# Rounded high halves of the weight chunks in the middle of the projection phase: produced by casting DMAs on the GpSimd queue instead of ScalarE copies

A Trainium2 kernel in raw Bass, reviewed for correctness before it was run.

## The reference

~~~python
import math
import jax, jax.numpy as jnp
from jax import lax
import numpy as np
D_MODEL = 1024
BATCH = 1
SEQ = 512
DEPTH = 1
EPS = 1e-6
CONV_CH = 512
CONV_K = 31
N_HEADS = 8
HEAD_DIM = 64
ATT_W = N_HEADS * HEAD_DIM
N_IDX_HEADS = 4
IDX_DIM = 64
TOPK_MAX = 256
Q_BLOCK = 128
NUM_BUCKETS = 32
MAX_DISTANCE = 128
SSM_HEADS = 8
SSM_HEAD_DIM = 64
SSM_INNER = SSM_HEADS * SSM_HEAD_DIM
SSM_GROUPS = 2
SSM_STATE = 128
SSM_CONV_K = 4
SSM_XBC = SSM_INNER + 2 * SSM_GROUPS * SSM_STATE
CHUNK = 128
D_MIX = CONV_CH + ATT_W + SSM_INNER
COL_SIZES = [CONV_CH, CONV_CH,
             ATT_W, ATT_W, ATT_W,
             N_IDX_HEADS * IDX_DIM, IDX_DIM, N_IDX_HEADS,
             SSM_INNER, SSM_XBC, SSM_HEADS]
SPLITS = [int(v) for v in np.cumsum(COL_SIZES)[:-1]]
D_IN = int(sum(COL_SIZES))
D_FF = 2816
FFN_CONV_K = 3
kernel_name = "hybrid_conv_dsa_ssd_block"
def rms_norm(x, g):
    xf = x.astype(jnp.float32)
    y = xf * lax.rsqrt(jnp.mean(xf * xf, axis=-1, keepdims=True) + EPS)
    return (y * g.astype(jnp.float32)).astype(x.dtype)
def layer_norm(x, g, b):
    xf = x.astype(jnp.float32)
    mu = jnp.mean(xf, axis=-1, keepdims=True)
    var = jnp.mean(jnp.square(xf - mu), axis=-1, keepdims=True)
    y = (xf - mu) * lax.rsqrt(var + EPS)
    return (y * g.astype(jnp.float32) + b.astype(jnp.float32)).astype(x.dtype)
def causal_dwconv(u, w, b):
    k_w, c = w.shape
    y = lax.conv_general_dilated(
        u, w[:, None, :].astype(u.dtype), window_strides=(1,), padding=[(k_w - 1, 0)],
        dimension_numbers=("NWC", "WIO", "NWC"), feature_group_count=c)
    return y + b.astype(u.dtype)
def t5_bucket(rel):
    n = jnp.maximum(rel, 0)
    max_exact = NUM_BUCKETS // 2
    nf = jnp.maximum(n, 1).astype(jnp.float32)
    large = max_exact + (jnp.log(nf / max_exact) / math.log(MAX_DISTANCE / max_exact)
                         * (NUM_BUCKETS - max_exact)).astype(jnp.int32)
    large = jnp.minimum(large, NUM_BUCKETS - 1)
    return jnp.where(n < max_exact, n, large)
def sparse_attention(q, k, v, iq, ik, iw, rel_bias):
    bsz, s_len = q.shape[0], q.shape[1]
    topk = min(TOPK_MAX, s_len // 4)
    n_blocks = s_len // Q_BLOCK
    s_pos = jnp.arange(s_len)
    def block(i):
        q0 = i * Q_BLOCK
        qb = lax.dynamic_slice_in_dim(q, q0, Q_BLOCK, 1)
        iqb = lax.dynamic_slice_in_dim(iq, q0, Q_BLOCK, 1)
        iwb = lax.dynamic_slice_in_dim(iw, q0, Q_BLOCK, 1)
        t_pos = q0 + jnp.arange(Q_BLOCK)
        dots = jnp.einsum("bqhd,bsd->bqsh", iqb, ik) * (IDX_DIM ** -0.5)
        score = jnp.einsum("bqsh,bqh->bqs", jax.nn.relu(dots), iwb) * (N_IDX_HEADS ** -0.5)
        causal = s_pos[None, :] <= t_pos[:, None]
        score = jnp.where(causal[None], score.astype(jnp.float32), -jnp.inf)
        _, idx = lax.top_k(score, topk)
        kg = jax.vmap(lambda kk, ii: kk[ii])(k, idx)
        vg = jax.vmap(lambda vv, ii: vv[ii])(v, idx)
        logits = jnp.einsum("bqhd,bqkhd->bqhk", qb, kg).astype(jnp.float32) * (HEAD_DIM ** -0.5)
        rel = t_pos[None, :, None] - idx
        bias = rel_bias[t5_bucket(rel)].astype(jnp.float32)
        logits = logits + jnp.transpose(bias, (0, 1, 3, 2))
        logits = jnp.where((rel >= 0)[:, :, None, :], logits, -jnp.inf)
        p = jax.nn.softmax(logits, axis=-1).astype(v.dtype)
        return jnp.einsum("bqhk,bqkhd->bqhd", p, vg)
    out = lax.map(block, jnp.arange(n_blocks))
    return jnp.transpose(out, (1, 0, 2, 3, 4)).reshape(bsz, s_len, ATT_W)
def ssd_scan(xh, dt, a, bm, cm):
    bsz, s_len, n_h, p_dim = xh.shape
    n_c = s_len // CHUNK
    rep = n_h // SSM_GROUPS
    bh = jnp.repeat(bm, rep, axis=2).reshape(bsz, n_c, CHUNK, n_h, SSM_STATE)
    ch = jnp.repeat(cm, rep, axis=2).reshape(bsz, n_c, CHUNK, n_h, SSM_STATE)
    xd = (xh.astype(jnp.float32) * dt[..., None]).reshape(bsz, n_c, CHUNK, n_h, p_dim)
    cs = jnp.cumsum((dt * a).reshape(bsz, n_c, CHUNK, n_h), axis=2)
    seg = cs[:, :, :, None, :] - cs[:, :, None, :, :]
    tri = jnp.tril(jnp.ones((CHUNK, CHUNK), dtype=bool))
    decay_ls = jnp.exp(jnp.where(tri[None, None, :, :, None], seg, -jnp.inf))
    scores = jnp.einsum("bclhn,bcshn->bclsh", ch, bh).astype(jnp.float32) * decay_ls
    y_diag = jnp.einsum("bclsh,bcshp->bclhp", scores, xd)
    decay_end = jnp.exp(cs[:, :, -1:, :] - cs)
    states = jnp.einsum("bclhn,bclh,bclhp->bchpn", bh.astype(jnp.float32), decay_end, xd)
    chunk_decay = jnp.exp(cs[:, :, -1, :])
    def step(h, inp):
        st, dec = inp
        return h * dec[:, :, None, None] + st, h
    h0 = jnp.zeros((bsz, n_h, p_dim, SSM_STATE), jnp.float32)
    _, prev = lax.scan(step, h0, (jnp.moveaxis(states, 1, 0), jnp.moveaxis(chunk_decay, 1, 0)))
    prev = jnp.moveaxis(prev, 0, 1)
    y_off = jnp.einsum("bclhn,bchpn,bclh->bclhp", ch.astype(jnp.float32), prev, jnp.exp(cs))
    return (y_diag + y_off).reshape(bsz, s_len, n_h, p_dim)
def setup_inputs(seed: int = 0) -> dict:
    key = jax.random.key(seed)
    ks = jax.random.split(key, 24)
    f32 = jnp.float32
    nrm = lambda k, shape, scale: jax.random.normal(k, shape, f32) * scale
    gain = lambda k, shape: 1.0 + 0.05 * jax.random.normal(k, shape, f32)
    dt0 = jnp.exp(jax.random.uniform(ks[14], (DEPTH, SSM_HEADS), f32, math.log(1e-3), math.log(1e-1)))
    return {
        "x": jax.random.normal(ks[0], (BATCH, SEQ, D_MODEL), f32),
        "rel_bias": nrm(ks[1], (NUM_BUCKETS, N_HEADS), 0.1),
        "norm_mix_g": gain(ks[2], (DEPTH, D_MODEL)),
        "w_in": nrm(ks[3], (DEPTH, D_MODEL, D_IN), D_MODEL ** -0.5),
        "conv_dw_w": nrm(ks[4], (DEPTH, CONV_K, CONV_CH), CONV_K ** -0.5),
        "conv_dw_b": nrm(ks[5], (DEPTH, CONV_CH), 0.02),
        "conv_ln_g": gain(ks[6], (DEPTH, CONV_CH)),
        "conv_ln_b": nrm(ks[7], (DEPTH, CONV_CH), 0.02),
        "q_norm_g": gain(ks[8], (DEPTH, HEAD_DIM)),
        "k_norm_g": gain(ks[9], (DEPTH, HEAD_DIM)),
        "ssm_conv_w": nrm(ks[10], (DEPTH, SSM_CONV_K, SSM_XBC), SSM_CONV_K ** -0.5),
        "ssm_conv_b": nrm(ks[11], (DEPTH, SSM_XBC), 0.02),
        "dt_bias": dt0 + jnp.log(-jnp.expm1(-dt0)),
        "a_log": jnp.log(jax.random.uniform(ks[12], (DEPTH, SSM_HEADS), f32, 1.0, 16.0)),
        "d_skip": gain(ks[13], (DEPTH, SSM_HEADS)),
        "ssm_norm_g": gain(ks[15], (DEPTH, SSM_INNER)),
        "w_out": nrm(ks[16], (DEPTH, D_MIX, D_MODEL), D_MIX ** -0.5),
        "norm_ffn_g": gain(ks[17], (DEPTH, D_MODEL)),
        "w_up": nrm(ks[18], (DEPTH, D_MODEL, 2 * D_FF), D_MODEL ** -0.5),
        "ffn_conv_w": nrm(ks[19], (DEPTH, FFN_CONV_K, 2 * D_FF), FFN_CONV_K ** -0.5),
        "ffn_conv_b": nrm(ks[20], (DEPTH, 2 * D_FF), 0.02),
        "w_down": nrm(ks[21], (DEPTH, D_FF, D_MODEL), D_FF ** -0.5),
    }
def reference(x, rel_bias, norm_mix_g, w_in, conv_dw_w, conv_dw_b, conv_ln_g, conv_ln_b,
              q_norm_g, k_norm_g, ssm_conv_w, ssm_conv_b, dt_bias, a_log, d_skip, ssm_norm_g,
              w_out, norm_ffn_g, w_up, ffn_conv_w, ffn_conv_b, w_down):
    bsz, s_len, _ = x.shape
    for i in range(DEPTH):
        h = rms_norm(x, norm_mix_g[i])
        proj = h @ w_in[i]
        ca, cg, q, k, v, iq, ik, iw, z, xbc, dt = jnp.split(proj, SPLITS, axis=-1)
        u = ca * jax.nn.sigmoid(cg)
        u = causal_dwconv(u, conv_dw_w[i], conv_dw_b[i])
        u = jax.nn.silu(layer_norm(u, conv_ln_g[i], conv_ln_b[i]))
        qh = rms_norm(q.reshape(bsz, s_len, N_HEADS, HEAD_DIM), q_norm_g[i])
        kh = rms_norm(k.reshape(bsz, s_len, N_HEADS, HEAD_DIM), k_norm_g[i])
        vh = v.reshape(bsz, s_len, N_HEADS, HEAD_DIM)
        att = sparse_attention(qh, kh, vh,
                               iq.reshape(bsz, s_len, N_IDX_HEADS, IDX_DIM), ik, iw, rel_bias)
        xbc = jax.nn.silu(causal_dwconv(xbc, ssm_conv_w[i], ssm_conv_b[i]))
        xs, bm, cm = jnp.split(xbc, [SSM_INNER, SSM_INNER + SSM_GROUPS * SSM_STATE], axis=-1)
        xs_h = xs.reshape(bsz, s_len, SSM_HEADS, SSM_HEAD_DIM)
        dtf = jax.nn.softplus(dt.astype(jnp.float32) + dt_bias[i].astype(jnp.float32))
        a = -jnp.exp(a_log[i].astype(jnp.float32))
        y = ssd_scan(xs_h, dtf, a,
                     bm.reshape(bsz, s_len, SSM_GROUPS, SSM_STATE),
                     cm.reshape(bsz, s_len, SSM_GROUPS, SSM_STATE))
        y = (y + d_skip[i].astype(jnp.float32)[:, None] * xs_h.astype(jnp.float32)).astype(x.dtype)
        y = rms_norm(y.reshape(bsz, s_len, SSM_INNER) * jax.nn.silu(z), ssm_norm_g[i])
        x = x + jnp.concatenate([u, att, y], axis=-1) @ w_out[i]
        h = rms_norm(x, norm_ffn_g[i])
        f = causal_dwconv(h @ w_up[i], ffn_conv_w[i], ffn_conv_b[i])
        fa, fg = jnp.split(f, 2, axis=-1)
        x = x + (jax.nn.silu(fg) * fa) @ w_down[i]
    return x
_drawn_inputs = setup_inputs
def setup_inputs(seed=0):
    import zlib
    import numpy as np
    out = dict(_drawn_inputs(seed))
    spreads = {}
    factors = {'rel_bias': 7.377,
     'conv_dw_b': 4.379,
     'conv_ln_g': 2.891,
     'conv_ln_b': 8.0,
     'q_norm_g': 8.0,
     'k_norm_g': 8.0,
     'ssm_conv_b': 3.871,
     'd_skip': 4.747,
     'ffn_conv_b': 4.471}
    for name, (base, spread) in spreads.items():
        noise = np.random.default_rng([zlib.crc32(name.encode()), seed]).standard_normal(out[name].shape)
        drawn = base * np.exp(spread * noise) if base else spread * noise
        out[name] = __import__('jax').numpy.asarray(drawn.astype(out[name].dtype))
    for name, factor in factors.items():
        out[name] = (out[name] * factor).astype(out[name].dtype)
    return out
~~~

## The kernel before

This version passed the check below.

Parts that the change does not touch are left out, as marked.

~~~python
from contextlib import ExitStack
import numpy as np
import concourse.bass as bass
from concourse import mybir
ALU = mybir.AluOpType
ACT = mybir.ActivationFunctionType
AX_X = mybir.AxisListType.X
F32 = mybir.dt.float32
F32R = mybir.dt.float32r
BF16 = mybir.dt.bfloat16
P = 128
SEQ, DM = 512, 1024
NT = SEQ // P
KD = DM // P
EPS = 1e-6
CONV_CH, CONV_K = 512, 31
NH, HD = 8, 64
NPAIR = NH // 2
NIH, ID = 4, 64
TOPK = 128
NBUCKET, MAXDIST = 32, 128
SH, SP_, SG, SK = 8, 64, 2, 4
D_FF, FK = 2816, 3
NF = D_FF // P
COLS = np.cumsum([0, CONV_CH, CONV_CH, 512, 512, 512, NIH * ID, ID, NIH, 512, 1024, SH])
C_CA, C_CG, C_Q, C_K, C_V, C_IQ, C_IK, C_IW, C_Z, C_XBC, C_DT = [int(v) for v in COLS[:-1]]
MASKED = -3.0e38
TAKEN = -3.3e38
NG = 640
R_CB, R_LG, R_LB, R_SW, R_SB, R_FB = 0, 4, 8, 12, 44, 52
R_QG, R_KG = 96, 97
N_ROW0 = 98
R_CW = N_ROW0
R_FW = R_CW + CONV_K * 4
N_PRM = R_FW + FK * 2 * NF
MIX_TILE = {"att": 4, "conv": 0, "ssm": 8}
CHUNKS = [("conv", 0), ("iq", 0), ("conv", 1)]
for what in "qkv":
    CHUNKS += [(what, 0), (what, 1)]
CHUNKS += [("conv", 2), ("conv", 3)] + [("xbc", j) for j in range(4)] + [("z", 0), ("z", 1)]
CHUNKS += [("out", (g, half)) for g in MIX_TILE for half in range(2)]
UP0 = len(CHUNKS)
NP2 = NF // 2
CHUNKS += [("up", j // 2 + NP2 * (j % 2)) for j in range(NF)]
DN0 = len(CHUNKS)
ND = 2 * NP2
NRAW, NHI, NPART, AHEAD = 4, 3, 5, 4
NSLOT = 2
PE_MASK = LOGIT = SEGACT = True
UNIT_AT = [0, 1, 2, 3, 4, 6, 7, 9, 11, 13, 15, 17, 19, 21, 23, 25]
BF_CONSTS = 3
def bucket_onehot():
# ... lines 53 to 55 left out
    large = half + (np.log(nf / np.float32(half)) / np.float32(np.log(MAXDIST / half))
                    * np.float32(NBUCKET - half)).astype(np.int32)
    b = np.where(n < half, n, np.minimum(large, NBUCKET - 1))
    return (np.arange(NBUCKET)[:, None] == b[None, :]).astype(np.float32)
FILL = {6: "aa", 7: "aaa", 8: "aaa", 10: "1121", 11: "1212", 12: "31213", 14: "2131",
        15: "21321", 16: "23112", 18: "31", 19: "23", 20: "121", 22: "31213", 23: "21a3",
        24: "21123a1", 25: "2", 26: "3", 27: "12", 28: "13", 30: "a213", 31: "12a13",
        32: "21321a", 33: "123", 34: "123", 35: "a121", 36: "32a3", 38: "232a", 39: "3223a",
        40: "2323", 42: "a232", 43: "a33a3", 44: "3a3a", 46: "3d3", 47: "d", 48: "addd",
        50: "add", 51: "a", 52: "ddda", 54: "ddd", 55: "a", 56: "ddda", 58: "ddd", 59: "ad",
        60: "dadd", 62: "dadd", 63: "dddd", 64: "d"}
POOL_SLOTS = {1: {15: 1, 16: 2, 21: 2, 22: 1, 23: 2, 24: 2, 29: 2, 30: 2, 31: 1, 32: 2, 33: 2,
                  34: 1, 35: 2, 36: 1, 37: 2, 38: 2, 39: 1, 40: 2, 41: 1},
              2: {43: 1, 44: 2, 45: 1, 46: 2, 47: 2, 48: 1, 49: 2, 50: 1, 51: 2, 52: 2, 53: 1,
                  54: 2, 55: 1, 56: 2, 57: 2, 58: 1, 59: 2, 60: 2, 61: 1, 62: 1}}
LN_SLOTS = (67, 67, 68, 68)
LNT_SLOTS = (70, 70, 71, 71)
CLO_SLOTS = (71, 71, 72, 72)
LATE_LO = CHUNKS.index(("out", ("att", 1)))
SSD_SLOTS = (68, 72, 76, 80)
DW_POOL = (1, 2)
POOL_COLS = 640
POOL_LO = []
def turn_banks(b):
    return 1 if 2 * P * (b + 1) <= 512 else 2
def make_plan():
    slots = [[("mg", n // 4, n % 4)] for n in range(4 * UP0)]
    front = [[] for _ in slots]
    def put(n, *steps):
        slots[n] += steps
    fill = [[] for _ in slots]
    for c in range(1, UP0 + 1):
        fill[4 * c - 4].append(("hi", c))
        fill[4 * c - (2 if c == LATE_LO else 3 if c < UP0 else 4)].append(("lo", c))
    streams = {str(b): iter([(k, b, r) for r in range(TOPK // 8) for k in ("topmax", "topmark")]
                            + [("sel", b)]) for b in (1, 2, 3)}
    for j in range(4):
        streams["abcd"[j]] = iter([("dw", j, i) for i in range(CONV_K)])
    def spread(steps, a, b):
        for i, st_ in enumerate(steps):
            fill[a + i * (b - a + 1) // len(steps)].append(st_)
    at = {c: 4 * n for n, c in enumerate(CHUNKS[:UP0])}
    put(2, ("prm",))
    put(3, ("ev", "cg", 0), ("ev", "ca", 0), ("small",), ("ev", "ik", 0))
    put(4, ("iwT",), ("dt", 0))
    put(5, ("dt", 1))
    put(6, ("ev", "iq", 0), ("dt", 2))
    put(8, ("ev", "iq", 1))
    for n, b, hs in ((8, 1, (0, 1, 2, 3)), (9, 2, (0, 1, 2, 3)), (10, 3, (0, 1)), (11, 3, (2, 3))):
        put(n, *[("idx", b, h) for h in hs])
    put(1, ("gtab",))
    for w, what in enumerate("qk"):
        n = at[(what, 1)]
        for t in range(NT):
# ... lines 110 to 130 left out
    for j in range(4):
        n = at[("conv", j)]
        if j:
            put(n + 2, ("ev", "cg", j))
            put(n + 4, ("ev", "ca", j))
        fill[n + 5].append(("glu", j))
    for j, counts in POOL_SLOTS.items():
        at_ = [n for n, k in counts.items() for _ in range(k)]
        for i, n in enumerate(at_):
            fill[n].append(("dw", j, i))
            if i:
# ... lines 142 to 150 left out
    for m in range(8):
        n = at[("xbc", 0)] + 2 * m + 2
        put(n, ("xbase", m))
        put(n + 1, *[("xtap", m, i) for i in range(1, SK)])
# ... lines 155 to 160 left out
    put(at[("z", 1)] + 6, ("siluz",))
    for t, n in enumerate(SSD_SLOTS):
        put(n, ("csr", t))
        front[n + 1].append(("seg", t))
# ... lines 165 to 175 left out
    for c in range(at[("out", ("att", 0))], 4 * UP0 - 1):
        (g, half), t = CHUNKS[c // 4][1], c % 4
        put(c + 1, ("wo", g, half, t))
    last = 4 * UP0 - 1
# ... lines 180 to 186 left out
PLAN = [("sqx", 0), ("norm", 0), ("sqx", 1), ("sqx", 2), ("norm", 1), ("sqx", 3), ("norm", 2),
        ("norm", 3), ("hTev", 0), ("hTev", 1), ("hi", 0), ("hTev", 2), ("hTev", 3), ("hTlo", 0),
        ("hTlo", 1), ("hTlo", 2), ("hTlo", 3), ("lo", 0), ("wsplit",)] + make_plan()
HT_LAST = ("hT", NT - 1, 1)
# ... lines 191 to 270 left out
HIGH = []
# ... lines 272 to 279 left out
FFN_BANK = [(len(ACC) + i) % 4 for i in range(4)]
ROUND0 = [(len(ACC) + i) // 4 for i in range(4)]
RING = {}
# ... lines 283 to 285 left out
PAIR_BANK = [(7, 4), (5, 6), tuple(FFN_BANK[0:2]), tuple(FFN_BANK[2:4])]
FIRST = (("m6", 1, 0), ("m2", 0, 2), ("m4", 2, 3), ("m1", 3, 1))
SECOND = (("m5", 2, 0), ("m3", 0, 2), ("m7", 1, 1))
DRAINS = [(len(ACC) + 3 - b) // 4 for b in range(4)]
DRAINS += [sum(RING[g][2] == b for g in AUX) for b in (4, 5, 6)] + [len(OUT)]
def build(nc, x, rel_bias, norm_mix_g, w_in, conv_dw_w, conv_dw_b, conv_ln_g, conv_ln_b, q_norm_g,
# ... lines 292 to 295 left out
    gdram = nc.dram_tensor("distance_table", (NH, NG), F32, kind="Internal").ap()
    wsums = nc.dram_tensor("weight_sums", (NP2 * P, 2560), F32, kind="Internal").ap()
    with ExitStack() as ctx:
# ... lines 299 to 310 left out
        K = 1024
# ... lines 312 to 336 left out
        ws_hi = at("small_hi", [P, KD, ID + 12], F32R, r4 + 4608)
        ws_lo = at("small_lo", [P, KD, ID + 12], F32R, r4 + 9216)
        oneh = at("onehot_sb", [NBUCKET, NG], F32, r5)
        relb = at("relb", [NBUCKET, NH], F32, r5 + 2560)
# ... lines 341 to 395 left out
        draw = [wraw[:, DN0 % 2, :], at("down_raw1", [P, 2048], F32, mix0 + 76 * K)[:, :],
                wraw[:, 1 - DN0 % 2, :], at("down_raw3", [P, 2048], F32, h0)[:, :]]
        dhi = [whi[:, DN0 % 2, :], whi[:, 1 - DN0 % 2, :],
               at("down_hi2", [P, 2048], F32R, h0 + 8 * K)[:, :]]
        dlo = [wlo[:, DN0 % 2, :], wlo[:, 1 - DN0 % 2, :],
               at("down_lo2", [P, 2048], F32R, h0 + 16 * K)[:, :]]
        assert max(top[0], ffn + 16 * K) <= nc.sbuf_usable_end
        MIX = {"att": (att_hi, att_lo), "conv": (conv_hi, conv_lo), "ssm": (ssm_hi, ssm_lo)}
        free = [0]
        def col(n):
            free[0] += n
            return st[:, free[0] - n:free[0]]
        ssq, rstd = col(NT), col(NT)
        half_neg = col(32)
# ... lines 410 to 417 left out
        ncs = col(32)
        yss, yrs = col(NT), col(NT)
        bn6 = col(6)
        mv = col(2 * NT).rearrange("p (t c) -> p t c", c=2)
        lnr = col(NT)
        ssq2, rstd2 = col(2 * NT).rearrange("p (t h) -> p t h", h=2), col(NT)
        warm = col(2)
        assert free[0] <= 832
        bank = [ctx.enter_context(nc.psum_tensor(f"bank{b}", [P, 512], F32)) for b in range(8)]
        def sem(name):
            return ctx.enter_context(nc.semaphore(name))
        s_x = [sem(f"x_landed{t}") for t in range(NT)]
        s_const, s_rows, s_small, s_hbc, s_oneh = (
            sem(n) for n in ("consts_made", "rows_landed", "small_landed",
                             "head_params_landed", "onehot_landed"))
        s_gout, s_trev, s_x2, s_yout, s_gm, s_gf = (
            sem(n) for n in ("gtable_stored", "trev_landed", "x2_landed", "y_stored",
                             "gm_row_landed", "gf_row_landed"))
        w_landed = [sem(f"w_landed{n}") for n in range(NSLOT)]
        w_hi_ready, w_lo_ready = sem("w_hi_ready"), sem("w_lo_ready")
        pool_lo_ready = sem("pool_lo_ready")
        ws_hi_ready, ws_lo_ready = sem("ws_hi_ready"), sem("ws_lo_ready")
        acc_step, aux_done, out_done = sem("acc_step"), sem("aux_done"), sem("out_done")
        drained = [sem(f"drained{b}") for b in range(8)]
        dve_step, act_step, pool_step = sem("dve_step"), sem("act_step"), sem("pool_step")
        hi_evac = sem("hi_evac")
        ssq_ready, ms_ready, rstd_ready = sem("ssq_ready"), sem("ms_ready"), sem("rstd_ready")
        xn_ready = sem("xn_ready")
        sig_ready, glu_ready = sem("sig_ready"), sem("glu_ready")
        top_step = {b: sem(f"top_step{b}") for b in (1, 2, 3)}
        dw_taps = [sem(f"dw_taps{j}") for j in range(4)]
        dwp_ready = sem("dw_product_ready")
        relu_ready, relu_used, sel_ready = sem("relu_ready"), sem("relu_used"), sem("sel_ready")
        sq_used, qkms_ready, rqk_ready, qkn_ready = (
            sem(n) for n in ("sq_used", "qkms_ready", "rqk_ready", "qkn_ready"))
        exp_ready, rp_ready, prob_ready, bf_ready = (
            sem(n) for n in ("exp_ready", "rp_ready", "prob_ready", "bf_consts_ready"))
        ncs_ready = sem("ncs_ready")
        rows_ready = sem("cs_rows_ready")
        nx_ready, dte_ready, dtu_ready, dtl_ready, dta_ready = (
            sem(n) for n in ("nx_ready", "dte_ready", "dtu_ready", "dtl_ready", "dta_ready"))
        xbase_ready, xtap_ready, xbc_ready = sem("xbase_ready"), sem("xtap_ready"), sem("xbc_ready")
        z_ready = sem("z_ready")
# ... lines 461 to 480 left out
        def ps(*key):
            return bank[RING[key][2]]
        def finished(eng, *key):
            ring, n = RING[key][:2]
            if ring in ("acc", "out"):
                eng.wait_ge(acc_step if ring == "acc" else out_done, STEP[key])
            else:
                eng.wait_ge(aux_done, n + 1)
        def evacuated(eng, *key):
            eng.wait_ge(drained[RING[key][2]], RING[key][3] + 1)
        def drain(ins, *key):
            ins.then_inc(drained[RING[key][2]], 1)
        def claim(eng, *key):
            if RING[key][3]:
                eng.wait_ge(drained[RING[key][2]], RING[key][3])
        def tap(eng, j, i):
            c = R_CW + 4 * (CONV_K - 1 - i) + j
            w = prm[:, c:c + 1]
            if i == 0:
                eng.wait_ge(glu_ready, j + 1)
                eng.tensor_scalar(u_acc[:, j, :], u_in[:, j, :], w,
                                  prm[:, R_CB + j:R_CB + j + 1], ALU.mult, ALU.add)\
                    .then_inc(dw_taps[j], 1)
            else:
                eng.wait_ge(dw_taps[j], i)
                eng.scalar_tensor_tensor(
                    out=u_acc[:, j, i:], in0=u_in[:, j, 0:SEQ - i], scalar=w,
                    in1=u_acc[:, j, i:], op0=ALU.mult, op1=ALU.add).then_inc(dw_taps[j], 1)
        def parts_of(p):
            a = part4[:, :, :] if p % NPART == NPART - 1 else part[:, p % NPART, :, :]
            return a[:, 0, :], a[:, 1, :]
        def width(p):
            return 2048 if p < NP2 else 1536
        def part_lo(eng, c, ready):
            cols = slice(0, POOL_COLS) if ready is pool_lo_ready else \
                slice(POOL_COLS if c in POOL_LO else 0, 2048)
            eng.wait_ge(w_hi_ready, c + 1)
            slot = c % NSLOT
            eng.tensor_tensor(wlo[:, slot, cols], wraw[:, slot, cols],
                              whi[:, slot, cols].bitcast(F32), ALU.subtract).then_inc(ready, 1)
        @block.sync
        def _(sp):
            def load(c):
                what, i = CHUNKS[c]
                if c >= NSLOT:
                    sp.wait_ge(w_lo_ready, c - NSLOT + 1)
                    if c - NSLOT in POOL_LO:
                        sp.wait_ge(pool_lo_ready, POOL_LO.index(c - NSLOT) + 1)
                slot = wraw[:, c % NSLOT, :]
                done = w_landed[c % NSLOT]
                if what in ("iq", "xbc"):
                    c0 = C_IQ if what == "iq" else C_XBC + 256 * i
                    src = w_in[:, c0:c0 + 256].rearrange("(k p) n -> p k n", p=P)
                    dst = slot.rearrange("p (k n) -> p k n", k=KD)
                    for a in (0, 4):
                        sp.dma_start(dst[:, a:a + 4], src[:, a:a + 4]).then_inc(done, 16)
                elif what in ("conv", "up"):
                    w, ca, cg = (w_in, C_CA, C_CG) if what == "conv" else (w_up, 0, D_FF)
                    dst = slot.rearrange("p (k s n) -> p k s n", k=KD, s=2)
                    for s, c0 in enumerate((cg, ca)):
                        src = w[:, c0 + P * i:c0 + P * i + P].rearrange("(k p) n -> p k n", p=P)
                        sp.dma_start(dst[:, :, s], src).then_inc(done, 16)
                else:
                    if what == "out":
                        src = w_out[P * MIX_TILE[i[0]]:P * (MIX_TILE[i[0]] + 4),
                                    512 * i[1]:512 * i[1] + 512]
                    else:
                        c0 = {"q": C_Q, "k": C_K, "v": C_V, "z": C_Z}[what]
                        src = w_in[512 * i:512 * i + 512, c0:c0 + 512]
                    src = src.rearrange("(k p) n -> p k n", p=P)
                    dst = slot.rearrange("p (k n) -> p k n", k=4)
                    for a in (0, 2):
                        sp.dma_start(dst[:, a:a + 2], src[:, a:a + 2]).then_inc(done, 16)
            def put_rows(r, v):
                sp.dma_start(rows[r % P:r % P + v.shape[0], r // P, :], v).then_inc(s_rows, 16)
            def vec(v):
                return v.rearrange("o (r c) -> (o r) c", c=P)
            for t in range(NT):
                sp.dma_start(x_sb[:, t, :], x[P * t:P * t + P, :]).then_inc(s_x[t], 16)
            load(0)
            wsrc = w_in.rearrange("(k p) n -> p k n", p=P)
            for c0, n, at_ in ((C_IK, ID, 0), (C_IW, NIH, ID), (C_DT, SH, ID + NIH)):
                sp.dma_start(ws_raw[:, :, at_:at_ + n], wsrc[:, :, c0:c0 + n]).then_inc(s_small, 16)
            sp.dma_start(oneh[:, :], onehot).then_inc(s_oneh, 16)
            sp.dma_start(relb[:, :], rel_bias).then_inc(s_oneh, 16)
            load(1)
            for w, v in enumerate((dt_bias, a_log, d_skip)):
                sp.dma_start(hbc[:, w, :], v.to_broadcast([P, SH])).then_inc(s_hbc, 16)
            sp.dma_start(gssm[:, :], ssm_norm_g.to_broadcast([P, 512])).then_inc(s_hbc, 16)
            put_rows(R_CB, vec(conv_dw_b))
            put_rows(R_LG, vec(conv_ln_g))
            put_rows(R_LB, vec(conv_ln_b))
            put_rows(R_SW, ssm_conv_w[0].rearrange("k (r c) -> (k r) c", c=P))
            put_rows(R_SB, vec(ssm_conv_b))
# ... lines 575 to 583 left out
            for s in PLAN:
                if s[0] == "lo" and s[1] + NSLOT < UP0 + 2:
                    load(s[1] + NSLOT)
                elif s[0] == "gtab":
                    evacuated(sp, "gt", 0)
# ... lines 589 to 591 left out
                    finished(sp, "hT", NT - 1, 1)
                    src = bass.AP(gdram.tensor, 0, [[1, P], [NG, NH], [1, 512]])
                    sp.wait_ge(xn_ready, NT)
                    sp.dma_start(tbias[:, :, :], src).then_inc(s_trev, 16)
                elif s == ("xt", 0):
                    for e in range(2):
# ... lines 598 to 613 left out
            def load_up(n, s):
                c = UP0 + 2 + s
                sp.wait_ge(w_lo_ready, n * 2 + (c - NSLOT + 1))
                dst = wraw[:, c % NSLOT, :].rearrange("p (k s n) -> p k s n", k=KD, s=2)
                for v, c0 in enumerate((D_FF, 0)):
                    src = w_up[:, bass.ds(n * P + (c0 + P * (1 + NP2 * s)), P)]
                    sp.dma_start(dst[:, :, v], src.rearrange("(k p) n -> p k n", p=P))\
                        .then_inc(w_landed[c % NSLOT], 16)
            load_up(0, 0)
            sp.wait_ge(acc_step, STEP[("wo", "conv", 1, NT - 1)])
            load_blocks(0)
            load_up(0, 1)
# ... lines 626 to 633 left out
            def load_down(p):
# ... lines 635 to 638 left out
                elif p == 3:
                    sp.wait_ge(acc_step, STEP0 + 2 * NF)
                elif p >= NRAW:
                    sp.wait_ge(w_lo_ready, DN0 + p - NRAW + 1)
                j = p % NP2
                r0, r1_ = P * j, P * (j + NP2)
                dst, done = draw[p % NRAW], d_landed[p % NRAW]
                if p < NP2:
                    sp.dma_start(dst[:, 0:512], w_down[r0:r0 + P, 0:512]).then_inc(done, 16)
                    sp.dma_start(dst[:, 512:2048], wsums[r0:r0 + P, 0:1536]).then_inc(done, 16)
                else:
                    sp.dma_start(dst[:, 0:1024], wsums[r0:r0 + P, 1536:2560]).then_inc(done, 16)
                    sp.dma_start(dst[:, 1024:1536], w_down[r1_:r1_ + P, 512:1024]).then_inc(done, 16)
            def store(t, half):
                f = slice(512 * half, 512 * half + 512)
# ... lines 654 to 664 left out
            load_down(ND - 1)
            for n, (t, half) in enumerate(((0, 1), (1, 1), (2, 1), (3, 1), (0, 0), (1, 0))):
                sp.wait_ge(x_added, 14 + 4 + n + 1)
                store(t, half)
            sp.wait_ge(s_yout, 16 * 2 * NT)
        @block.gpsimd
        def _(pool):
# ... lines 672 to 681 left out
            link(pool.affine_select(out=tri[:, :], in_=ones[:, :], compare_op=ALU.is_ge, fill=0.0,
                                    base=0, pattern=[[1, P]], channel_multiplier=-1))
            link(pool.memset(neg_l[:, :], 0.0))
            link(pool.affine_select(out=neg_q[:, :], in_=neg_l[:, :], compare_op=ALU.is_ge,
                                    fill=MASKED, base=0, pattern=[[-1, P]], channel_multiplier=1))
            link(pool.affine_select(out=neg_l[:, :], in_=neg_l[:, :], compare_op=ALU.is_ge,
                                    fill=MASKED, base=0, pattern=[[1, P]], channel_multiplier=-1))
            pool.sem_inc(s_const, 1)
            def inverse_root(out_, in_, ready):
                n = out_.free_size()
                pool.tensor_tensor(out_, in_, half_neg[:, 0:n], ALU.pow).then_inc(ready, 1)
            for s in PLAN:
                k = s[0]
                if k == "sqx":
                    t = s[1]
                    pool.wait_ge(ms_ready, t + 1)
                    inverse_root(rstd[:, t:t + 1], ssq[:, t:t + 1], rstd_ready)
                elif k == "qkms":
                    i = NT * "qk".index(s[1]) + s[2]
                    pool.wait_ge(qkms_ready, i + 1)
                    inverse_root(rqk[:, NH * i:NH * i + NH], ssqk[:, NH * i:NH * i + NH], rqk_ready)
                elif k == "dw" and s[1] in DW_POOL:
                    _, j, i = s
                    if i == 0:
                        tap(pool, j, i)
                    else:
                        pool.wait_ge(dw_taps[j], i)
                        pool.wait_ge(dwp_ready, DW_POOL.index(j) * (CONV_K - 1) + i)
                        pool.tensor_tensor(u_acc[:, j, i:], tapped[j][:, i % 4, 0:SEQ - i],
                                           u_acc[:, j, i:], ALU.add).then_inc(dw_taps[j], 1)
                elif k == "lo" and s[1] in POOL_LO:
                    part_lo(pool, s[1], pool_lo_ready)
                elif k == "seg":
                    t = s[1]
                    if t == 0:
                        finished(pool, "pv", NT - 1)
                        pool.wait_ge(dta_ready, 1)
                        pool.wait_ge(s_hbc, 64)
                        for tt in range(NT):
                            evacuated(pool, "xs", tt)
                        pool.wait_ge(ecs_ready, 1)
                    else:
                        finished(pool, "yd", t - 1)
# ... lines 725 to 729 left out
                    def per_head(ap):
                        return ap.unsqueeze(2).to_broadcast([P, SH, SP_])
                    pool.tensor_tensor(x3, v3, per_head(dtv[:, SH * t:SH * t + SH]), ALU.mult)\
                        .then_inc(xd_ready, 1)
# ... lines 734 to 738 left out
                elif k == "yms":
                    pool.wait_ge(yms_ready, s[1] + 1)
                    inverse_root(yrs[:, s[1]:s[1] + 1], yss[:, s[1]:s[1] + 1], yrs_ready)
                elif s[0] == "sq2" and s[2] == 1:
                    t = s[1]
                    pool.wait_ge(ms2_ready, t + 1)
                    inverse_root(rstd2[:, t:t + 1], ssq2[:, t, 0:1], rstd2_ready)
                elif k == "x2g":
                    t = s[1]
                    pool.wait_ge(s_gf, 16)
                    evacuated(pool, "wo", "ssm", 0, t)
                    pool.tensor_tensor(x2n[:, t, 0:512], x2[:, t, 0:512], gf_row[:, 0:512],
                                       ALU.mult).then_inc(x2g_ready, 1)
                elif k == "lnn":
                    pool.wait_ge(lnv_ready, s[1] + 1)
                    inverse_root(lnr[:, s[1]:s[1] + 1], mv[:, s[1], 1:2], lnr_ready)
        @block.scalar
        def _(act):
            n_link = [0]
            def link(ins):
                n_link[0] += 1
                ins.then_inc(act_step, 1)
                act.wait_ge(act_step, n_link[0])
            def high(out_, in_):
                act.activation(out_, in_, ACT.Copy).then_inc(hi_evac, 1)
            def take(dst, *key):
                finished(act, *key)
                drain(act.activation(dst, ps(*key)[:, :], ACT.Copy), *key)
            def split_hi(c):
                act.wait_ge(w_landed[c % NSLOT], 32 * (c // NSLOT + 1))
                if c >= NSLOT:
                    act.wait_ge(acc_step, STEP[("chunk", c - NSLOT)])
                act.activation(whi[:, c % NSLOT, :], wraw[:, c % NSLOT, :], ACT.Copy)\
                    .then_inc(w_hi_ready, 1)
            act.dma_start(gm_row[:, :], norm_mix_g.to_broadcast([P, DM])).then_inc(s_gm, 16)
            act.wait_ge(s_const, 1)
            act.activation(warm[:, 0:1], half_neg[:, 0:1], ACT.Square)
            def norm_hi(dst, key, t):
                for g in range(2):
                    finished(act, key, t, g)
                    high(dst[:, 4 * g:4 * g + 4, P * t:P * t + P],
                         ps(key, t, g)[:, :].rearrange("p (k q) -> p k q", k=4))
            for s in PLAN:
                k = s[0]
                if k == "prm":
                    finished(act, "prm")
                    drain(act.activation(prm[:, :], ps("prm")[:, 0:N_PRM], ACT.Copy), "prm")
                elif k == "gtab":
                    for i in range(2):
                        finished(act, "gt", i)
                        n = 512 if i == 0 else NG - 512
# ... lines 790 to 801 left out
                elif k == "ev":
# ... lines 803 to 811 left out
                    if s == ("ev", "z", 0):
                        act.wait_ge(dw_taps[DW_POOL[1]], CONV_K)
                    dst = {"iq": iqT, "v": v_tok, "z": z_tok, "cg": u_acc, "ca": u_in}.get(what)
                    take(dst[:, i, :], what, i)
                elif k == "glu":
                    j = s[1]
                    evacuated(act, "cg", j)
                    act.activation(u_acc[:, j, :], u_acc[:, j, :], ACT.Sigmoid).then_inc(sig_ready, 1)
                elif s == ("dt", 0):
# ... lines 821 to 824 left out
                elif s == ("dt", 1):
                    act.wait_ge(dtu_ready, 1)
                    act.activation(dtl, dtu, ACT.Ln).then_inc(dtl_ready, 1)
                elif k == "hi":
                    split_hi(s[1])
                elif k == "idx":
                    _, b, h = s
                    i = (b - 1) * NIH + h
                    W = P * (b + 1)
# ... lines 834 to 849 left out
                elif k == "qkT":
                    dst, g = (qT, R_QG) if s[1] == "q" else (kT, R_KG)
                    finished(act, *s)
                    evacuated(act, "prm")
                    drain(act.activation(dst[:, s[2], :], ps(*s)[:, :], ACT.Copy,
                                         scale=prm[:, g:g + 1]), *s)
                elif k == "xbase":
                    m = s[1]
                    finished(act, "xbc", m)
                    act.activation(xbcT[:, m, :], ps("xbc", m)[:, :], ACT.Identity,
                                   bias=prm[:, R_SB + m:R_SB + m + 1],
                                   scale=prm[:, R_SW + 24 + m:R_SW + 25 + m])\
                        .then_inc(xbase_ready, 1)
                elif k == "silux":
                    for m in range(8):
                        evacuated(act, "xbc", m)
                        act.activation(xbcT[:, m, :], xbcT[:, m, :], ACT.Silu).then_inc(xbc_ready, 1)
                elif k == "siluz":
# ... lines 868 to 878 left out
                elif k == "share":
                    u = s[1]
                    W = P * (u // NPAIR + 1)
# ... lines 882 to 886 left out
                elif k == "evT":
                    _, u, b, e = s
                    W = P * (b + 1)
# ... lines 890 to 976 left out
            def up_two(n, pair=False, last=False):
                for s in range(2):
# ... lines 979 to 981 left out
                    else:
                        act.wait_ge(w_landed[c % NSLOT], n * 32 + 32 * (c // NSLOT + 1))
                    act.wait_ge(acc_step, n * 4 + (STEP0 + 2 * s))
                    act.activation(whi[:, c % NSLOT, :], wraw[:, c % NSLOT, :], ACT.Copy)\
                        .then_inc(w_hi_ready, 1)
                    act.wait_ge(gg_ready, n * 2 + (s + 1))
                    for v in range(2):
                        act.wait_ge(acc_step, n * 4 + STEP0 + 2 * s + v + 1)
                        if last and (s, v) == (1, 1):
                            act.wait_ge(d_landed[1], 32)
# ... lines 992 to 1011 left out
            def down_hi(p):
                act.wait_ge(d_landed[p % NRAW], 32 * (p // NRAW + 1))
                if p == 2:
                    act.wait_ge(acc_step, STEP0 + 2 * NF)
                else:
                    act.wait_ge(pair_done, p - NHI + 1)
                act.activation(dhi[p % NHI][:, 0:width(p)], draw[p % NRAW][:, 0:width(p)], ACT.Copy)\
                    .then_inc(w_hi_ready, 1)
            def parts_hi(p):
                act.wait_ge(g_sum_ready, 2 * p + 2)
                if p == AHEAD:
                    act.wait_ge(acc_step, STEP0 + 2 * NF)
                else:
                    act.wait_ge(pair_done, p - NPART + 1)
                hi, sums = parts_of(p)[0], gsum[p % 2]
                n = 768 if p < NP2 else 512
                act.activation(hi[:, 0:n], sums[:, 0:n], ACT.Copy).then_inc(ghi_ready, 1)
                plain = g_raw[:, p + NP2, 256:512] if p < NP2 else g_raw[:, p - NP2, 0:256]
                act.activation(hi[:, n:n + 256], plain, ACT.Copy).then_inc(ghi_ready, 1)
            up_two(0)
            with act.Fori(1, AHEAD + 1) as n:
# ... lines 1033 to 1036 left out
            act.activation(dhi[1][:, 1024:2048], draw[1][:, 1024:2048], ACT.Copy)\
                .then_inc(w_hi_ready, 1)
            for p in range(2, ND):
                down_hi(p)
# ... lines 1041 to 1047 left out
        def _(dve):
# ... lines 1049 to 1062 left out
            for s in PLAN:
# ... lines 1064 to 1132 left out
                elif k == "idx":
                    _, b, h = s
                    i = (b - 1) * NIH + h
                    W = P * (b + 1)
# ... lines 1137 to 1159 left out
                elif k == "sel":
                    b = s[1]
                    W = P * (b + 1)
# ... lines 1163 to 1187 left out
                elif k == "logit":
                    _, u, b, hp = s
                    W = P * (b + 1)
# ... lines 1191 to 1375 left out
            def up_two(n, pair=False, last=False):
                for s in range(2):
                    c = UP0 + s + 1
                    dve.wait_ge(w_hi_ready, n * 2 + (c + 1))
                    dve.tensor_tensor(wlo[:, c % NSLOT, :], wraw[:, c % NSLOT, :],
                                      whi[:, c % NSLOT, :].bitcast(F32), ALU.subtract)\
# ... lines 1382 to 1413 left out
                    if last and s == 1:
                        dve.wait_ge(w1_hi_ready, 1)
                        dve.tensor_tensor(dlo[1][:, 0:1024], draw[1][:, 0:1024],
                                          dhi[1][:, 0:1024].bitcast(F32), ALU.subtract)\
                            .then_inc(w1_lo_ready, 1)
                        dve.wait_ge(w_hi_ready, DN0 + 2)
                        dve.tensor_tensor(dlo[1][:, 1024:2048], draw[1][:, 1024:2048],
                                          dhi[1][:, 1024:2048].bitcast(F32), ALU.subtract)\
# ... lines 1422 to 1437 left out
            def down_lo(p):
                dve.wait_ge(w_hi_ready, DN0 + p + 1)
                f = slice(0, width(p))
                dve.tensor_tensor(dlo[p % NHI][:, f], draw[p % NRAW][:, f],
# ... lines 1442 to 1531 left out
        def _(pe):
# ... lines 1533 to 1547 left out
            def first_pass(w, h, first, last, f=slice(0, SEQ)):
                w = w[:, 0, :].rearrange("p (k s n) -> p k s n", k=KD, s=2)
                for v in range(2):
# ... lines 1551 to 1553 left out
                    if last:
                        ins.then_inc(acc_step, 1)
            def turn_norm(src, key, t):
                for g in range(2):
                    if key == "h2T":
# ... lines 1559 to 1563 left out
                    ring = RING[(key, t, g)][0]
                    ins.then_inc({"acc": acc_step, "aux": aux_done, "out": out_done}[ring], 1)
            for s in PLAN:
                k = s[0]
# ... lines 1568 to 1574 left out
                elif k == "up0":
# ... lines 1576 to 1584 left out
                    if part:
                        ins.then_inc(acc_step, 1)
                elif k == "prm":
                    pe.wait_ge(s_const, 1)
# ... lines 1589 to 1595 left out
                elif k == "small":
                    pe.wait_ge(ws_lo_ready, 1)
                    claim(pe, "ik", 0)
                    product(ps("ik", 0)[0:ID + 12, :],
                            [(ws_hi[:, kk, :], ws_lo[:, kk, :], hhi[:, kk, :], hlo[:, kk, :])
                             for kk in range(KD)]).then_inc(aux_done, 1)
                elif k == "iwT":
                    evacuated(pe, "ik", 0)
# ... lines 1604 to 1616 left out
                elif k == "mg":
                    _, c, q = s
                    what, i = CHUNKS[c]
                    if c == 0:
                        if q == 0:
                            pe.wait_ge(w_hi_ready, 1)
                            claim(pe, "cg", 0)
                            claim(pe, "ca", 0)
# ... lines 1625 to 1643 left out
                    if what in ("iq", "xbc", "conv"):
# ... lines 1645 to 1650 left out
                        if q % 2:
                            ins.then_inc(acc_step, 1)
                        continue
                    w_h, w_l = (w[:, c % NSLOT, :].rearrange("p (k n) -> p k n", k=4)
# ... lines 1655 to 1676 left out
                    if whole or i == 1 or q == 3:
                        ins.then_inc(acc_step, 1)
                elif k == "idx":
                    _, b, h = s
# ... lines 1681 to 1693 left out
                elif k == "score":
# ... lines 1695 to 1697 left out
                    W = P * (b + 1)
# ... lines 1699 to 1711 left out
                elif k == "turn":
                    _, u, b, hp, bank_ = s
                    W = P * (b + 1)
# ... lines 1715 to 1829 left out
            for v in range(2):
                pe.wait_ge(drained[FFN_BANK[2 + v]], ROUND0[2 + v])
                channels(UP0 + 1, v, bank[FFN_BANK[2 + v]][:, :], range(KD)).then_inc(acc_step, 1)
            with pe.Fori(0, NF // 2 - 1) as n:
                for s in range(2):
                    c = UP0 + s
                    pe.wait_ge(w_lo_ready, n * 2 + (c + 3))
                    for v in range(2):
                        i = 2 * s + v
                        pe.wait_ge(drained[FFN_BANK[i]], n + (ROUND0[i] + 1))
                        channels(c, v, bank[FFN_BANK[i]][:, :], range(KD)).then_inc(acc_step, 1)
            def part_product(p, m, w_col, g_col, t, first, last):
                g_hi, g_lo = parts_of(p)
# ... lines 1843 to 1888 left out
_INS = ["x", "rel_bias", "norm_mix_g", "w_in", "conv_dw_w", "conv_dw_b", "conv_ln_g", "conv_ln_b",
        "q_norm_g", "k_norm_g", "ssm_conv_w", "ssm_conv_b", "dt_bias", "a_log", "d_skip",
        "ssm_norm_g", "w_out", "norm_ffn_g", "w_up", "ffn_conv_w", "ffn_conv_b", "w_down"]
def kernel(**inputs):
# ... lines 1893 to 1897 left out
    args = [nc.dram_tensor(n, a.shape, mybir.dt.from_np(a.dtype), kind="ExternalInput").ap()
            for n, a in arrays.items()]
    out = nc.dram_tensor("out_x", (1, SEQ, DM), F32, kind="ExternalOutput").ap()
# ... lines 1901 to 1904 left out
~~~

## The change

Every weight chunk is split into a float32r high part and a float32r remainder. For chunks 8 to 15 the change takes the high-part copy off ScalarE: GpSimd issues DMAs that read the same weights from DRAM and cast them straight into `whi`. ScalarE then only waits for the landing and raises `w_hi_ready`, so every consumer keeps its existing wait. The address arithmetic of `load` moves into `parts_of_chunk`, so that the raw load and the casting load use identical patterns.

~~~diff
--- before.py
+++ after.py
@@ -73,8 +73,9 @@
 CLO_SLOTS = (71, 71, 72, 72)
 LATE_LO = CHUNKS.index(("out", ("att", 1)))
 SSD_SLOTS = (68, 72, 76, 80)
 DW_POOL = (1, 2)
+CAST = range(8, 16)
 POOL_COLS = 640
 POOL_LO = []
 def turn_banks(b):
     return 1 if 2 * P * (b + 1) <= 512 else 2
@@ -435,8 +436,9 @@
                              "gm_row_landed", "gf_row_landed"))
         w_landed = [sem(f"w_landed{n}") for n in range(NSLOT)]
         w_hi_ready, w_lo_ready = sem("w_hi_ready"), sem("w_lo_ready")
         pool_lo_ready = sem("pool_lo_ready")
+        cast_landed = [sem(f"cast_landed{i}") for i in range(NSLOT)]
         ws_hi_ready, ws_lo_ready = sem("ws_hi_ready"), sem("ws_lo_ready")
         acc_step, aux_done, out_done = sem("acc_step"), sem("aux_done"), sem("out_done")
         drained = [sem(f"drained{b}") for b in range(8)]
         dve_step, act_step, pool_step = sem("dve_step"), sem("act_step"), sem("pool_step")
@@ -514,44 +516,45 @@
         def part_lo(eng, c, ready):
             cols = slice(0, POOL_COLS) if ready is pool_lo_ready else \
                 slice(POOL_COLS if c in POOL_LO else 0, 2048)
             eng.wait_ge(w_hi_ready, c + 1)
+            if c in CAST:
+                eng.wait_ge(w_landed[c % NSLOT], 32 * (c // NSLOT + 1))
             slot = c % NSLOT
             eng.tensor_tensor(wlo[:, slot, cols], wraw[:, slot, cols],
                               whi[:, slot, cols].bitcast(F32), ALU.subtract).then_inc(ready, 1)
+        def parts_of_chunk(c, slot):
+            what, i = CHUNKS[c]
+            if what in ("iq", "xbc"):
+                c0 = C_IQ if what == "iq" else C_XBC + 256 * i
+                src = w_in[:, c0:c0 + 256].rearrange("(k p) n -> p k n", p=P)
+                dst = slot.rearrange("p (k n) -> p k n", k=KD)
+                return [(dst[:, a:a + 4], src[:, a:a + 4]) for a in (0, 4)]
+            if what in ("conv", "up"):
+                w, ca, cg = (w_in, C_CA, C_CG) if what == "conv" else (w_up, 0, D_FF)
+                dst = slot.rearrange("p (k s n) -> p k s n", k=KD, s=2)
+                return [(dst[:, :, s], w[:, c0 + P * i:c0 + P * i + P]
+                         .rearrange("(k p) n -> p k n", p=P)) for s, c0 in enumerate((cg, ca))]
+            if what == "out":
+                src = w_out[P * MIX_TILE[i[0]]:P * (MIX_TILE[i[0]] + 4),
+                            512 * i[1]:512 * i[1] + 512]
+            else:
+                c0 = {"q": C_Q, "k": C_K, "v": C_V, "z": C_Z}[what]
+                src = w_in[512 * i:512 * i + 512, c0:c0 + 512]
+            src = src.rearrange("(k p) n -> p k n", p=P)
+            dst = slot.rearrange("p (k n) -> p k n", k=4)
+            return [(dst[:, a:a + 2], src[:, a:a + 2]) for a in (0, 2)]
         @block.sync
         def _(sp):
             def load(c):
-                what, i = CHUNKS[c]
                 if c >= NSLOT:
                     sp.wait_ge(w_lo_ready, c - NSLOT + 1)
                     if c - NSLOT in POOL_LO:
                         sp.wait_ge(pool_lo_ready, POOL_LO.index(c - NSLOT) + 1)
                 slot = wraw[:, c % NSLOT, :]
                 done = w_landed[c % NSLOT]
-                if what in ("iq", "xbc"):
-                    c0 = C_IQ if what == "iq" else C_XBC + 256 * i
-                    src = w_in[:, c0:c0 + 256].rearrange("(k p) n -> p k n", p=P)
-                    dst = slot.rearrange("p (k n) -> p k n", k=KD)
-                    for a in (0, 4):
-                        sp.dma_start(dst[:, a:a + 4], src[:, a:a + 4]).then_inc(done, 16)
-                elif what in ("conv", "up"):
-                    w, ca, cg = (w_in, C_CA, C_CG) if what == "conv" else (w_up, 0, D_FF)
-                    dst = slot.rearrange("p (k s n) -> p k s n", k=KD, s=2)
-                    for s, c0 in enumerate((cg, ca)):
-                        src = w[:, c0 + P * i:c0 + P * i + P].rearrange("(k p) n -> p k n", p=P)
-                        sp.dma_start(dst[:, :, s], src).then_inc(done, 16)
-                else:
-                    if what == "out":
-                        src = w_out[P * MIX_TILE[i[0]]:P * (MIX_TILE[i[0]] + 4),
-                                    512 * i[1]:512 * i[1] + 512]
-                    else:
-                        c0 = {"q": C_Q, "k": C_K, "v": C_V, "z": C_Z}[what]
-                        src = w_in[512 * i:512 * i + 512, c0:c0 + 512]
-                    src = src.rearrange("(k p) n -> p k n", p=P)
-                    dst = slot.rearrange("p (k n) -> p k n", k=4)
-                    for a in (0, 2):
-                        sp.dma_start(dst[:, a:a + 2], src[:, a:a + 2]).then_inc(done, 16)
+                for dst, src in parts_of_chunk(c, slot):
+                    sp.dma_start(dst, src).then_inc(done, 16)
             def put_rows(r, v):
                 sp.dma_start(rows[r % P:r % P + v.shape[0], r // P, :], v).then_inc(s_rows, 16)
             def vec(v):
                 return v.rearrange("o (r c) -> (o r) c", c=P)
@@ -699,8 +702,13 @@
                 elif k == "qkms":
                     i = NT * "qk".index(s[1]) + s[2]
                     pool.wait_ge(qkms_ready, i + 1)
                     inverse_root(rqk[:, NH * i:NH * i + NH], ssqk[:, NH * i:NH * i + NH], rqk_ready)
+                elif k == "hi" and s[1] in CAST:
+                    c = s[1]
+                    pool.wait_ge(acc_step, STEP[("chunk", c - NSLOT)])
+                    for dst, src in parts_of_chunk(c, whi[:, c % NSLOT, :]):
+                        pool.dma_start(dst, src).then_inc(cast_landed[c % NSLOT], 16)
                 elif k == "dw" and s[1] in DW_POOL:
                     _, j, i = s
                     if i == 0:
                         tap(pool, j, i)
@@ -764,8 +772,12 @@
             def take(dst, *key):
                 finished(act, *key)
                 drain(act.activation(dst, ps(*key)[:, :], ACT.Copy), *key)
             def split_hi(c):
+                if c in CAST:
+                    act.wait_ge(cast_landed[c % NSLOT], 32 * ((c - CAST[0]) // NSLOT + 1))
+                    act.sem_inc(w_hi_ready, 1)
+                    return
                 act.wait_ge(w_landed[c % NSLOT], 32 * (c // NSLOT + 1))
                 if c >= NSLOT:
                     act.wait_ge(acc_step, STEP[("chunk", c - NSLOT)])
                 act.activation(whi[:, c % NSLOT, :], wraw[:, c % NSLOT, :], ACT.Copy)\
~~~

## The check

The check is the build for the chip, then a run in the instruction-level simulator with its race detector on. The run must end, and the outputs must be finite and agree with the reference within bounds. The ways it can end:

A. it passes
B. a data race: two accesses to the same memory (SBUF, PSUM or DRAM) that nothing orders, a PSUM bank conflict among them
C. a semaphore race: a wait that different increments can meet, or an increment or clear that is not ordered with a wait and can change what the wait sees
D. deadlock or hang: instructions wait on each other for ever, whether the build finds the cycle, the simulator stops, or the run times out
E. NaN or inf turns up in an output or on the way
F. wrong values: finite, but they differ from the reference by more than the check allows
G. a read of memory that was never written or still holds another tile's data, or an access out of bounds
H. the build refuses the kernel: no space, an operand or instruction that the hardware rules do not allow, or a check of the builder such as low-precision accumulation
I. the chip stops the program with an error

## The review, before the run

**Chunks affected.** `CHUNKS` puts v0 at 7, v1 at 8, conv 2 and 3 at 9 and 10, xbc 0 to 3 at 11 to 14, z0 at 15 and z1 at 16. `CAST = range(8, 16)` therefore covers v1 through z0, four chunks per slot.

**Overwriting `whi`.** Pool issues after `pool.wait_ge(acc_step, STEP[("chunk", c - NSLOT)])`, the same condition ScalarE used. The last step of chunk c-2 follows PE's reads of both halves. The low half follows VectorE's read of `whi` through `w_lo_ready`. For c = 8 the earlier writer is ScalarE's copy of chunk 6, ordered by the same chain. For c = 16 ScalarE writes again after `acc_step` for chunk 14, and it has already waited for that chunk's cast. Safe.

**Reading `whi`.** The chain is DMA, `cast_landed`, ScalarE's wait, `act.sem_inc(w_hi_ready, 1)`, then the VectorE and PE waits. Safe.

**`cast_landed` counts.** Each chunk issues two DMAs of 16. The wait is `32 * ((c - CAST[0]) // NSLOT + 1)`: slot 0 gets 32, 64, 96, 128 for 8, 10, 12, 14, and slot 1 the same for 9, 11, 13, 15. A chunk's DMAs start only after PE used the chunk two earlier, which needed the previous wait to pass. No two chunks are in flight on one semaphore.

**`wraw`.** ScalarE no longer waits for the raw load, so `w_hi_ready` no longer implies that `wraw` landed. `part_lo` adds `eng.wait_ge(w_landed[c % NSLOT], 32 * (c // NSLOT + 1))`. For c = 8 this is 160, which is five loads (0, 2, 4, 6, 8) of 32. `load(10)` waits for `w_lo_ready` 9, so the count cannot run past 160 early. Chunk 16 waits for 288, nine loads. The loop formulas for the up weights are unchanged because the totals are unchanged.

**Order of increments on `w_hi_ready`.** This place deserves the least trust. `sem_inc` is a sequencer instruction and does not wait for earlier activations. The doubtful pair is chunk 7's activation increment and chunk 8's bare increment, since VectorE waits for 8.
- hi 7 sits at slot 24, lo 7 at 25 and hi 8 at 28.
- Pool's cast 8 waits for chunk 6's last product, at slot 27.
- The k products finish at slots 24 to 27. If their mean-square steps follow directly, VectorE raises `qkms_ready` after its lo 7 wait, and Pool waits for that before issuing cast 8. That orders the two increments, but the placing lines are left out.
- At the other end, the bare increment of 15 precedes activation 16 in program order. Bare increments follow one another in order.

**Deadlock.** Every new wait points to an earlier or the same step of `PLAN`: Pool's hi c needs `mg(c-2, 3)`, ScalarE's needs Pool's same step, and VectorE's needs a load issued at `lo` c-2. Pool's later depthwise adds and inverse roots are delayed but not cyclically needed.

**Lost ordering on ScalarE.** It drops its direct `acc_step` wait, but `cast_landed` carries it through Pool's issue.

**Build rules.** The Trainium skill's DMA page gives casts to the GpSimd path only, and counts any float32r destination as a cast. The queue is right. A conv DMA has 128 × 8 runs of 512 bytes, about 64 per engine and side, which is small. The residual risk is whether the builder left descriptor scratch out; the layout is asserted against `nc.sbuf_usable_end`.

**Shapes and coverage.** The refactor reproduces each branch: 2 × 4 × 256, 8 × 2 × 128 and 2 × 2 × 512 columns each fill all 2048. No unwritten bytes remain.

**Numerics.** `wlo = wraw - whi` compensates for whichever way the cast rounds. Only a cast that left the bits unrounded would lose the remainder. The index projections that drive selection, and the q/k projections, are outside the range.

**Chances.** A 0.69, B 0.05, C 0.07, D 0.03, E 0.01, F 0.05, G 0.01, H 0.08, I 0.01.

Forecast: A

## The result

The version passed the check. It also gave the right result on a Trainium2 chip.

## An earlier try

An earlier version of this change failed with a data race:

~~~text
RaceCondition: Single-core race (core 0)
READ(w_raw_59) without proper synchronization with prior op WRITE(w_raw_59) that updates w_landed0 to 144, but this READ only waited on w_landed0 >= 128. The prior op is SDMA packets on HWDGE queue of SP (qSPDynamicHW) engines 0,1,2,3,4,5,6,7,8,9,10,11,12,13,14,15 (#44 on engine 0).
Prior Instruction I-190 :  SP DMACopy wait:S[w_lo_ready]>=7 out=[dt.float32@w_raw_59_set:[[4096, 128], [512, 2], [1, 512]]] in=[dt.float32@in_w_in_set+2269184:[[4428, 128], [566784, 2], [1, 512]]] queue=qSPDynamicHW mode=Copy oob_is_err=True cce_op=AluOpType.bypass single_packet=False ant_dge_precooked=True  update:S[w_landed0]+=16
Current Instruction I-2196 : DVE TensorTensor wait:S[w_hi_ready]>=9 out=[dt.float32r@w_lo_61_set:[[4096, 128], [1, 2048]]] in=[dt.float32@w_raw_59_set:[[4096, 128], [1, 2048]], dt.float32@w_hi_60_set:[[4096, 128], [1, 2048]]] op=AluOpType.subtract  update:S[w_lo_ready]++1
~~~

From that version to this one:

~~~diff
--- before.py
+++ after.py
@@ -511,18 +511,20 @@
         def parts_of(p):
             a = part4[:, :, :] if p % NPART == NPART - 1 else part[:, p % NPART, :, :]
             return a[:, 0, :], a[:, 1, :]
         def width(p):
             return 2048 if p < NP2 else 1536
         def part_lo(eng, c, ready):
             cols = slice(0, POOL_COLS) if ready is pool_lo_ready else \
                 slice(POOL_COLS if c in POOL_LO else 0, 2048)
             eng.wait_ge(w_hi_ready, c + 1)
+            if c in CAST:
+                eng.wait_ge(w_landed[c % NSLOT], 32 * (c // NSLOT + 1))
             slot = c % NSLOT
             eng.tensor_tensor(wlo[:, slot, cols], wraw[:, slot, cols],
                               whi[:, slot, cols].bitcast(F32), ALU.subtract).then_inc(ready, 1)
         def parts_of_chunk(c, slot):
             what, i = CHUNKS[c]
             if what in ("iq", "xbc"):
                 c0 = C_IQ if what == "iq" else C_XBC + 256 * i
                 src = w_in[:, c0:c0 + 256].rearrange("(k p) n -> p k n", p=P)
                 dst = slot.rearrange("p (k n) -> p k n", k=KD)
~~~

## Which parts matter

Each of these was run through the same check:

- the change without its part at lines 703 to 768 (from `elif k == "dw" and s[1] in DW_POOL:`) of the kernel before: passed the check

## Why

**The raw half, where the earlier try failed.** Before the change, `split_hi` waited for `w_landed` before ScalarE's copy, so VectorE inherited that order through `w_hi_ready`. For a cast chunk, ScalarE now waits only for `cast_landed`, and the raw load of `wraw` by SP is a separate DMA. `part_lo` still reads `wraw`.

The earlier try shows the gap. The reading instruction waits `w_hi_ready>=9`, which is `c + 1` for c = 8. The unordered write waits `w_lo_ready>=7`, which is `c - NSLOT + 1` for the same chunk. It raises `w_landed0` to 144, the first of chunk 8's two raw DMAs, after four loads of 32. The reader was known only to have waited for 128, the value ScalarE awaited for chunk 6.

The version shown adds `eng.wait_ge(w_landed[c % NSLOT], 32 * (c // NSLOT + 1))` under `if c in CAST:`. For c = 8 that is 160, both DMAs of the fifth load into slot 0. `load(10)` first needs `w_lo_ready` at 9, so a later load cannot supply any of the 160. This guarded wait is the only difference between the failing and the passing version.

**The cast half: overwriting `whi`.** GpSimd issues behind `pool.wait_ge(acc_step, STEP[("chunk", c - NSLOT)])`, the same condition ScalarE used for its copy.

**The cast half: landing.** Each chunk adds 32 to the semaphore of its own slot. The waits `32 * ((c - CAST[0]) // NSLOT + 1)` are 32, 64, 96 and 128 on each slot. Two slips can be reasoned out, neither run:
- With `c // NSLOT + 1` in place of the offset, chunk 8 would wait for 160 on a semaphore that can reach at most 128, and ScalarE would stop there.
- With one semaphore for both slots, the `acc_step` wait alone would not keep chunks 8 and 9 from being in flight together, because it is for chunk 7's products and not for cast 8. Where nothing else orders the two casts, increments of one could then meet the wait of the other.

**Queue and dtype.** The destination is float32r, so the transfer counts as a cast. The Trainium skill's page "DMA: Bandwidth & Descriptors" ties casts to the GpSimd path, and `pool.dma_start` uses it. The same patterns from SP or ScalarE would break that rule (not run).

**Order on `w_hi_ready`.** Chunk 7 raises it when an activation completes; chunk 8 raises it with a bare `act.sem_inc(w_hi_ready, 1)`. The check accepted this. The printed code does not show in full what keeps increment 8 behind activation 7, since the placing of several steps is left out.

**The run with a part left out.** It drops both the GpSimd DMAs and the new branch in `split_hi`, so ScalarE copies again. It passed, so `parts_of_chunk` reproduces the old loads and the extra `w_landed` wait does no harm when ScalarE still makes the copy. It does not test the cast path; the full version's pass does.

**Values.** `wlo` is computed as `wraw` minus `whi`, so the pair follows whatever rounding the cast applied. The full version passed the value comparison and also came out right on the chip. No run isolates how the cast rounds.

## On a chip

The chip run gave the right result, but one good run does not prove the order of chunk 7's activation increment against chunk 8's bare one on `w_hi_ready` for every timing. The Trainium skill's PSUM page says a sequencer-only semaphore operation waits only for earlier instructions to be dispatched, not completed. Nothing shown gives the time saved or lost by moving the copies to GpSimd's descriptor generation.

## The review in hindsight

The forecast of A was right. The step that decided it was the remark that "`w_hi_ready` no longer implies that `wraw` landed", followed at once by the added wait and its value of 160 for chunk 8. The earlier try failed at exactly that place, with 144 against 128, so the review had located the hazard and the line that closes it.

The count of 288 for chunk 16 and the per-slot counts of `cast_landed` also agree with the code. The place it trusted least, the order of increments on `w_hi_ready`, produced no report. It rightly marked that argument as resting on lines left out. No real flaw shows.

## What to carry to other kernels

When one engine's wait covered two facts at once, here that the raw weights had landed and that the high half was made, moving that engine's work elsewhere can drop one of them for every later reader. List each buffer the downstream instruction reads and find the wait that covers each one separately. Check the awaited number against the running total, and confirm that the next use of the slot cannot add to it early.
